# A change to a kernel

A Trainium2 kernel in raw Bass. Each change is traced through the code before it is run; then its result is given, and at the end why.

## The inputs

From the reference program:

~~~python
D_MODEL = 2048
BATCH = 1
SEQ = 256
DEPTH = 2
GRID_W = 64
CTX_LEN = 256
D_MIX = D_MODEL
D_CONV = D_MIX // 4
D_LRU = D_MIX // 4
HEAD_DIM = 128
N_Q_HEADS = (D_MIX // 2) // HEAD_DIM
N_KV_HEADS = 2
GQA_GROUP = N_Q_HEADS // N_KV_HEADS
D_ATTN = N_Q_HEADS * HEAD_DIM
D_KV = N_KV_HEADS * HEAD_DIM
CONV_WIDTH = 31
LRU_CONV_WIDTH = 4
LRU_BLOCKS = 8
LRU_BLOCK = D_LRU // LRU_BLOCKS
LRU_C = 8.0
WINDOW = 128
Q_BLOCK = 128
ROPE_BASE = 10000.0
EPS = 1e-6
OFF_LRU_X = 0
OFF_K = OFF_LRU_X + D_LRU
OFF_V = OFF_K + D_KV
OFF_MEM_END = OFF_V + D_KV
OFF_CONV_GLU = OFF_MEM_END
OFF_CONV_GATE = OFF_CONV_GLU + 2 * D_CONV
OFF_LRU_GATE = OFF_CONV_GATE + D_CONV
OFF_Q = OFF_LRU_GATE + D_LRU
OFF_ATTN_GATE = OFF_Q + D_ATTN
D_IN = OFF_ATTN_GATE + D_ATTN
kernel_name = "hybrid_conv_rglru_swa_prefix_dit"
_drawn_inputs = setup_inputs
def setup_inputs(seed: int = 0) -> dict:
    key = jax.random.key(seed)
    ks = jax.random.split(key, 24)
    f32 = jnp.float32
    def nrm(k, shape, s):
        return jax.random.normal(k, shape, f32) * s
    a0 = jax.random.uniform(ks[20], (DEPTH, 2, D_LRU), f32, 0.9, 0.999)
    return {
        "x": nrm(ks[0], (BATCH, SEQ, D_MODEL), 1.0),
        "c": nrm(ks[1], (BATCH, D_MODEL), 1.0),
        "ctx": nrm(ks[2], (BATCH, CTX_LEN, D_MODEL), 1.0),
        "c_ctx": nrm(ks[3], (D_MODEL,), 1.0),
        "norm_g": 1.0 + nrm(ks[4], (DEPTH, D_MODEL), 0.02),
        "w_ada": nrm(ks[5], (DEPTH, D_MODEL, 3 * D_MODEL), 0.5 * D_MODEL ** -0.5),
        "b_ada": nrm(ks[6], (DEPTH, 3 * D_MODEL), 0.02),
        "w_in": nrm(ks[7], (DEPTH, D_MODEL, D_IN), D_MODEL ** -0.5),
        "dw_w": nrm(ks[8], (DEPTH, CONV_WIDTH, D_CONV), CONV_WIDTH ** -0.5),
        "dw_b": nrm(ks[9], (DEPTH, D_CONV), 0.02),
        "ln_g": 1.0 + nrm(ks[10], (DEPTH, D_CONV), 0.02),
        "ln_b": nrm(ks[11], (DEPTH, D_CONV), 0.02),
        "pw_w": nrm(ks[12], (DEPTH, D_CONV, D_CONV), D_CONV ** -0.5),
        "pw_b": nrm(ks[13], (DEPTH, D_CONV), 0.02),
        "lru_conv_w": nrm(ks[14], (DEPTH, 2, LRU_CONV_WIDTH, D_LRU), LRU_CONV_WIDTH ** -0.5),
        "lru_conv_b": nrm(ks[15], (DEPTH, 2, D_LRU), 0.02),
        "lru_w_r": nrm(ks[16], (DEPTH, 2, LRU_BLOCKS, LRU_BLOCK, LRU_BLOCK), LRU_BLOCK ** -0.5),
        "lru_b_r": nrm(ks[17], (DEPTH, 2, D_LRU), 0.02),
        "lru_w_i": nrm(ks[18], (DEPTH, 2, LRU_BLOCKS, LRU_BLOCK, LRU_BLOCK), LRU_BLOCK ** -0.5),
        "lru_b_i": nrm(ks[19], (DEPTH, 2, D_LRU), 0.02),
        "lru_lam": jnp.log(a0) - jnp.log1p(-a0),
        "attn_sink": nrm(ks[21], (DEPTH, N_Q_HEADS), 1.0),
        "w_out": nrm(ks[22], (DEPTH, D_MIX, D_MODEL), D_MIX ** -0.5),
        "final_g": 1.0 + nrm(ks[23], (D_MODEL,), 0.02),
    }
def setup_inputs(seed=0):
    import zlib
    import numpy as np
    out = dict(_drawn_inputs(seed))
    spreads = {}
    factors = {'ctx': 2.679,
     'norm_g': 8.0,
     'b_ada': 3.052,
     'dw_b': 8.0,
     'ln_g': 8.0,
     'ln_b': 8.0,
     'pw_b': 8.0,
     'lru_conv_b': 5.924,
     'lru_b_r': 8.0,
     'lru_b_i': 8.0,
     'attn_sink': 8.0,
     'final_g': 2.881}
    for name, (base, spread) in spreads.items():
        noise = np.random.default_rng([zlib.crc32(name.encode()), seed]).standard_normal(out[name].shape)
        drawn = base * np.exp(spread * noise) if base else spread * noise
        out[name] = __import__('jax').numpy.asarray(drawn.astype(out[name].dtype))
    for name, factor in factors.items():
        out[name] = (out[name] * factor).astype(out[name].dtype)
    return out
~~~

## The kernel

This version passes the check below. Parts that the changes do not touch are left out, as marked.

~~~python
from contextlib import ExitStack
import numpy as np
import concourse.bass as bass
from concourse import mybir
F32 = mybir.dt.float32
F32R = mybir.dt.float32r
ACT = mybir.ActivationFunctionType
ALU = mybir.AluOpType
AX = mybir.AxisListType
P = 128
D = 2048
DT = D // P
LAT, CTX = 256, 256
TOK = LAT + CTX
LAYERS = 2
HD = 128
HEADS, KV_HEADS, GROUP = 8, 2, 4
SCALE = HD ** -0.5
QB = 128
# ... lines 20 to 24 left out
ADA_KINDS = 3
SHIFT, SCL, GATE = range(3)
# ... lines 27 to 33 left out
BLOCKS = [[("x", t) for t in range(CT)] + first + REST for first in (KV + GLU, GLU + KV)]
NB = len(BLOCKS[0])
B_OUT = NB - DT
B_Q = BLOCKS[0].index(("q", 0))
# ... lines 38 to 40 left out
SIDE = 4
QT = DT // 4
CK = 2
CHUNKS = DT // CK
FRONT = 4
# ... lines 46 to 52 stand in the diff
LRU_TAPS = [[7, 8, 10, 12], [4, 6, 9, 11]]
LRU_MM = [[8, 10, 12, 14], [6, 9, 11, 13]]
LRU_ROOT = [[9, 11, 13, 15], [7, 10, 12, 14]]
LRU_SCAN = [[10, 12, 14, 16], [8, 11, 13, 15]]
CONV_AT = [12, 8]
CONV_TAPS = [[4, 3, 2, 3, 3, 4, 3, 3, 3, 3, 4, 3, 3, 3, 3, 3, 3, 3, 3, 3],
             [1, 1, 2, 0, 6, 7, 6, 5, 1, 2, 3, 2, 1, 3, 2, 4, 4, 1, 2, 3, 3, 3]]
LN_SUM, LN_VAR, LN_ACT = [32, 31], [33, 33], [34, 34]
# ... lines 61 to 68 stand in the diff
KV_SPLIT = 18
SPLIT = (0,)
ROW_GATES = (0,)
ROPE_AT = [{9: 4, 10: 5, 17: 16, 18: 17, 19: 18, 20: 19, 25: 24, 26: 25, 27: 26, 28: 27},
           {13: 12, 14: 13, 17: 16, 18: 17, 19: 18, 20: 19, 25: 24, 26: 25, 27: 26, 28: 27}]
def groups(l):
    if l == 0:
        out, s = {}, 22
        for kv in range(KV_HEADS):
            for ctx in (False, True):
                for qb in range(2):
                    out[s] = (kv, qb, ctx)
                    s += 2
        return out
    return {s: (kv, qb, False) for s, (kv, qb) in zip(LAST_GROUPS, ((0, 0), (0, 1), (1, 0), (1, 1)))}
# ... lines 84 to 128 left out
def stream():
    plan, gates = ada_plan(), gate1_plan()
    s = []
    for g in range(GROUPS):
        first, chunks = ada0(g), [("chunk", c) for c in group_chunks(g)]
# ... lines 134 to 153 left out
class Counts:
# ... lines 155 to 162 left out
    def up(self, name, *key, by=1):
        s = self.sem(name)
        self.n[name] += by
        self.marks[(name, *key)] = self.n[name]
        return s, by
    def at(self, name, *key):
        return self.sem(name), self.known[(name, *key)] if self.known else 1
    def ago(self, name, n=0):
        return self.sem(name), self.n[name] - n
def program(nc, io, known):
    ctx = ExitStack()
    with ctx:
        def sb(name, shape, dt=F32):
            return ctx.enter_context(nc.sbuf_tensor(name, shape, dt))
        def both(name, shape):
            base = nc.sbuf_base
            return sb(name, shape), nc.alloc_sbuf_tensor_at(name + "_r", shape, F32R, offset=base)
        def pb(name, shape):
            return ctx.enter_context(nc.psum_tensor(name, shape, F32))
# ... lines 182 to 189 stand in the diff
        wl = sb("w_lo", [P, 4, DT // 2 * P], F32R)
        T, TR = both("T", [P, 8, TOK])
        glu = sb("glu", [P, CT, 2, PAD + LAT + PAD])
        qreg = sb("qreg", [P, HEADS * TOK])
# ... lines 194 to 196 left out
        tbuf = sb("tbuf", [P, TOK])
        lnr = sb("lnr", [P, TOK])
        cstat = sb("cstat", [P, c_at(DT - 1) + 32])
        adasb = lnr
        small = sb("small", [P, N_SMALL])
        der = sb("der", [P, LAYERS * (2 * 2 * CT + 2 * CT + HEADS)])
        ada = sb("ada", [P, LAYERS, 2, ADA_KINDS * DT])
        A = sb("A", [P, LAYERS, 2, DT])
        st = sb("stats", [P, 6, 4])
# ... lines 206 to 212 left out
        psS = pb("psum_scores", [P, 4, TOK])
# ... lines 214 to 220 left out
        at = {}
# ... lines 222 to 238 left out
        s4n, s4 = cut(LAYERS * 2 * CT), cut(LAYERS * 2 * CT)
        lnhg, lnhb = cut(LAYERS * CT), cut(LAYERS * CT)
        nsink = cut(LAYERS * HEADS)
        C = Counts(nc, ctx, known)
        STREAM = stream()
        where = {s: i for i, s in enumerate(STREAM)}
        PLAN, GATES = ada_plan(), gate1_plan()
        GLOB = LAYERS * NB
        opened = where["w", OPEN[0]]
        beside_ring = [k for b, tiles in SCALE_ON_DVE.items() if b > SCALE_RING for k in tiles]
# ... lines 249 to 255 stand in the diff
            elif item[0] == "chunk":
                SLOT.append(CHUNK_SLOTS[item[1] % 2])
            else:
                SLOT.append(ADA0_SLOTS[n % len(ADA0_SLOTS)])
                n += 1
        def arrived(item):
            i = where[item]
            return C.sem(f"raw{SLOT[i]}"), 16 * SLOT[:i + 1].count(SLOT[i])
        def slot(i):
            if SLOT[i] < NRAW:
                return raw[:, SLOT[i], :]
            if SLOT[i] == GLU_SLOT:
                return glu[:, :, :, :].rearrange("p t s w -> p (t s w)")[:, 0:DT * P]
            if SLOT[i] == KV_SLOT:
# ... lines 270 to 306 left out
        def bank(gb):
            l, b = divmod(gb, NB)
            if 6 <= b < OPEN[l]:
                return psM[:, :]
            return psS[:, b - 2, :] if 2 <= b < OPEN[l] else pB[gb % 2][:, :]
        def k_tile(b, i):
            return (i + CT) % DT if b >= B_OUT else i
        def y_parts(l):
            return slice(0, TOK) if l == 0 else slice(LAT, TOK)
        def y_at(l, b):
            if l == 0:
                return [CT - 1] if b == B_OUT else []
            if b == B_OUT:
                return list(range(CT))
            if l and b in (B_OUT - 3, B_OUT - 2):
                half = (DT - CT) // 2
                return list(range(CT + (b - B_OUT + 3) * half, CT + (b - B_OUT + 4) * half))
            return []
# ... lines 325 to 332 stand in the diff
            return qreg[:, i * DT * P:(i + 1) * DT * P]
        def Yv(l, m):
            return Y[:, m, :] if l == 0 else Y[:, m, LAT:TOK]
        def segs(ap):
            return ap.rearrange("p (s t) -> p s t", t=LAT)
# ... lines 338 to 341 left out
        def final_parts():
            return [(sum(FINAL[:i]), n) for i, n in enumerate(FINAL)]
# ... lines 344 to 355 left out
        def conv_taps(l, b):
# ... lines 357 to 360 left out
            first = sum(plan[:b - CONV_AT[l]])
# ... lines 362 to 374 left out
        def _(sp):
            sp.dma_start(small[:, 0:N_FIRST], io["small"][:, 0:N_FIRST]).then_inc(*C.up("small_in", by=16))
# ... lines 377 to 379 left out
            sp.dma_start(T[:, 5, 0:3 * P], io["exact"]).then_inc(*C.up("exact_in", by=16))
            def gate_weights(l):
                sp.wait_ge(*(C.at("bd_zero", l) if l not in ROW_GATES else used(last_of(BD_SLOT))))
                for g in range(2):
                    for j in range(2):
                        side, part = (64 * (g ^ j), 0) if l in ROW_GATES else (64 * j, g)
                        sp.dma_start(bd[64 * j:64 * j + 64, part, :, side:side + 64],
                                     io["lru_w"][l, g, j]).then_inc(*C.up("bd_in", l, g, j, by=16))
            def residual(m):
                if m < 2:
                    sp.wait_ge(*C.at("att_out", 0, max(groups(0))))
                else:
                    sp.wait_ge(*C.at("evac_dve", B_OUT + m - 2))
                sp.dma_start(T[:, m % 2, :], io["xT"][:, m, :]).then_inc(*C.up(f"xs{m % 2}", m, by=16))
            def turn(l, s):
# ... lines 395 to 398 left out
                sp.wait_ge(*C.at("evac_act", l * NB + b))
                if n >= 2:
                    sp.wait_ge(*C.at("rope", l, *BLOCKS[l][order[n - 2]]))
                elif l:
                    sp.wait_ge(*C.at("ln_n", 0, CT - 1))
                    sp.wait_ge(*C.at("ada_tp", 1, GATE))
                if l == 0:
                    for step, items in PLAN.items():
                        for rows in items:
                            if step < s and rows[2] == DT - 1:
                                sp.wait_ge(*C.at("ada_tp", *rows[:2]))
# ... lines 410 to 415 left out
            for i, item in enumerate(STREAM):
                freed = None
                if SLOT[i] in SLOT[:i]:
                    freed = i - 1 - SLOT[:i][::-1].index(SLOT[i])
                    sp.wait_ge(*used(freed))
# ... lines 421 to 426 left out
                elif item[0] == "chunk":
                    src = io["w_blocks"][0:OPEN[0], :, item[1] * CK * P:(item[1] + 1) * CK * P].rearrange("b p c -> p b c")
                    dst = dst[:, 0:OPEN[0] * CK * P].rearrange("p (b c) -> p b c", b=OPEN[0])
                elif item[0] == "open":
# ... lines 431 to 433 left out
                elif item[0] == "ada0":
                    kind, c, g = item[1:]
                    k0, n = group_k(c)
                    rows, cols, at0 = D // n, n * P, kind * D + k0 * P
                    src = io["w_ada"][0, g * rows:(g + 1) * rows, at0:at0 + cols].rearrange("(j p) c -> p j c", p=P)
                    dst = dst.rearrange("p (j c) -> p j c", c=cols)
                elif item[0] == "pw":
                    src = io["pw"][item[1]]
# ... lines 442 to 451 stand in the diff
                    src = io["w_ada"][l, k * P:(k + 1) * P, kind * D:(kind + 1) * D]
                sp.dma_start(dst, src).then_inc(C.sem(f"raw{SLOT[i]}"), 16)
                if item == ("chunk", 1):
                    sp.dma_start(small[:, N_FIRST:N_SMALL], io["small"][:, N_FIRST:N_SMALL]
                                 ).then_inc(*C.up("later_in", by=16))
                if item == ("w", OPEN[0] + 1):
# ... lines 458 to 471 stand in the diff
        def _(pool):
            nc.gpsimd.memset(cstat[:, :], 0.0).then_inc(*C.up("cstat_zero"))
            nc.gpsimd.memset(eps[:, :], EPS).then_inc(*C.up("eps_set"))
            nc.gpsimd.memset(pick[:, :], 0.0).then_inc(*C.up("pick_zero"))
            pool.wait_ge(*C.at("pick_zero"))
# ... lines 477 to 483 stand in the diff
                        pool.wait_ge(*used(last_of(slot_of_q)))
                if l:
                    pool.wait_ge(*C.at("ada_mm", 1, SCL, DT - 1))
                nc.gpsimd.memset(lrux[:, :, :, :], 0.0).then_inc(*C.up("lrux_zero", l))
# ... lines 488 to 493 stand in the diff
            def ada_mm(l, kind, k):
                pe.wait_ge(*arrived(("ada", l, kind, k)))
                w = raw_of(("ada", l, kind, k))
                if k == 0:
                    pe.wait_ge(*(C.at("ada_out", *before(l, kind)) if (l, kind) != (0, GATE) else C.at("ada0_sum", SHIFT, GROUPS - 1)))
                for j in range(4):
                    last = mm(psA[32 * j:32 * j + 32, :], cstat[:, c_at(k):c_at(k) + 32], w[:, j * TOK:(j + 1) * TOK],
                              start=(k == 0), stop=(k == DT - 1), tile_position=(0, 32 * j))
                last.then_inc(*C.up("ada_mm", l, kind, k))
            def scale_sum():
                pe.wait_ge(*C.at("pick_set"))
                pe.wait_ge(*C.at("scale_acc", DT - 1, 1))
                for i in range(2):
                    for j in range(4):
                        last = mm(psA[32 * j:32 * j + 32, :], pick[:, 32 - i:64 - i], scale_part(i)[:, j * TOK:(j + 1) * TOK],
                                  start=False, stop=(i == 1), tile_position=(0, 32 * j))
                last.then_inc(*C.up("ada_mm", 1, SCL, DT - 1))
            def gate_sum():
                pe.wait_ge(*C.at("ada_out", 1, SCL))
                pe.wait_ge(*C.at("gate_acc", DT - 1))
                for j in range(4):
                    last = mm(psA[32 * j:32 * j + 32, :], ones[:, 0:32], kv[:, j * TOK:(j + 1) * TOK],
                              start=True, stop=True, tile_position=(0, 32 * j))
                last.then_inc(*C.up("ada_mm", 1, GATE, DT - 1))
# ... lines 518 to 520 left out
            def ada_tp(l, kind):
                pe.wait_ge(*C.at("ada_rows", l, kind))
                for j in range(4):
                    last = nc.tensor.transpose(psA[:, j * P:(j + 1) * P], adasb[:, j * P:(j + 1) * P], ident)
                last.then_inc(*C.up("ada_tp", l, kind))
            def ada0_mm(kind, c, g):
# ... lines 527 to 531 left out
                for r in range(4):
                    j = 2 * (4 * g + r) if tiles == CK else 4 * g + r
                    o = c_at(j) - (4 if kind == SHIFT else 0)
                    last = mm(psA[32 * r:32 * r + 32, :], cstat[:, o:o + 32], w[:, r * TOK:(r + 1) * TOK],
                              start=(kind == SCL and g == 0), stop=(kind == SHIFT and g == tiles - 1),
                              tile_position=(0, 32 * r))
                last.then_inc(*C.up("ada0_mm", kind, c, g))
            def ada0_tp(c):
                pe.wait_ge(*C.at("ada0_rows", c))
                for j in range(4):
                    last = nc.tensor.transpose(psA[:, j * P:(j + 1) * P], T[:, 6, j * P:(j + 1) * P], ident)
                last.then_inc(*C.up("ada0_tp", c))
            def rms_mm(l):
                n = TOK if l < LAYERS else LAT
                if l == 0:
                    pe.wait_ge(*C.at("rms_add", l, DT - 1))
                    mm(psS[:, 0, 0:n], ones, T[:, 4, 0:n], start=True, stop=True).then_inc(*C.up("rms_mm", l))
# ... lines 549 to 561 left out
            def mm_group(g):
                step = 0
                tp, steps = beside(g)
                for c, front in [(c, front) for c in group_chunks(g) for front in (True, False)]:
                    u = chunk_unit(c, front)
                    pe.wait_ge(*C.at("lo", u))
                    for i in range(CK):
# ... lines 569 to 571 left out
                        for n, b in enumerate(chunk_blocks(front)):
                            if k == 0 and b == 2:
                                pe.wait_ge(*C.at("rms_std", 0))
                            ps = bank(b)
                            at = (n * CK + i) * P
                            hi, lo = wh[:, u % 4, at:at + P], wl[:, u % 4, at:at + P]
                            mm(ps, hi, hh[:, k, :], start=(k == 0), stop=False)
                            mm(ps, hi, hl[:, k, :], start=False, stop=False)
                            last = mm(ps, lo, hh[:, k, :], start=False, stop=(k == DT - 1))
# ... lines 581 to 589 left out
            def quarter_products(quarter, pair, i, t=slice(0, TOK)):
                k = quarter * QT + i
                u = quarter_unit(quarter, pair)
                for c, b in enumerate((2 * pair, 2 * pair + 1)):
                    ps = bank(NB + b)
                    at = (c * QT + i) * P
                    hi, lo = wh[:, u % 4, at:at + P], wl[:, u % 4, at:at + P]
                    mm(ps[:, t], hi, hh[:, k, t], start=(k == 0 and t.start == 0), stop=False)
                    mm(ps[:, t], hi, hl[:, k, t], start=False, stop=False)
                    last = mm(ps[:, t], lo, hh[:, k, t], start=False, stop=(k == DT - 1))
                if i == QT - 1 and t.stop == TOK:
                    last.then_inc(*C.up("mm", u))
            def mm_first_quarter():
                for pair in range(SIDE // 2):
                    pe.wait_ge(*C.at("lo", quarter_unit(0, pair)))
                for b in range(2):
                    pe.wait_ge(*released(NB + b - 2))
                for s in range(2):
                    for i in range(QT):
                        pe.wait_ge(*C.at("h_lo", 1, i, s))
# ... lines 610 to 613 left out
            def mm_quarter(quarter, pair):
                pe.wait_ge(*C.at("lo", quarter_unit(quarter, pair)))
                for i in range(QT):
                    if pair == 0:
                        pe.wait_ge(*C.at("h_lo", 1, quarter * QT + i, 1))
                    quarter_products(quarter, pair, i)
            def mm_half(gb, j, s=None):
                l, b = divmod(gb, NB)
                n = width(l, b)
                ps = bank(gb)
                u = unit(l, b, j)
                pe.wait_ge(*C.at("lo", u))
                if j == 0 and b == PW_AT + 1:
                    pe.wait_ge(*C.at("pw_out", l, CT - 2))
                elif j == 0 and b >= OPEN[l] and s != 1:
                    pe.wait_ge(*released(gb - 2 if b - 2 >= OPEN[l] else l * NB + b % 2))
                slot = u % 4
                t = y_parts(l) if b >= B_OUT else slice(0, n)
                cols = slice(0, n)
                if s is not None:
                    t = cols = tokens(s)
                if s == 1 and j == 0:
                    pe.wait_ge(*C.at("evac_lat", gb))
                for i in range(DT // 2):
                    at = j * DT // 2 + i
                    k = k_tile(b, at)
# ... lines 640 to 649 stand in the diff
                if s != 0:
                    last.then_inc(*C.up("mm", u))
                elif j:
                    last.then_inc(*C.up("mm_lat", gb))
# ... lines 654 to 658 left out
            def lru_mm(l, t):
# ... lines 660 to 666 left out
                for d in range(2):
                    for j in range(2):
                        if l in ROW_GATES:
                            rows = slice(64 * j, 64 * j + 64)
                            last = mm(psS[:, 2 * d + j, :], bd[rows, 0, d * CT + t, :], lru_x(t, d)[rows, :, :],
                                      start=True, stop=True, tile_position=(64 * j, 0))
                        else:
                            last = mm(psS[:, 2 * d + j, :], bd[:, j, d * CT + t, :], lru_x(t, d), start=True, stop=True)
                last.then_inc(*C.up("lru_mm", l, t))
            def scores(l, s):
# ... lines 677 to 688 left out
                if l in SPLIT:
                    k_hi, k_lo = (x[:, kv * TOK:(kv + 1) * TOK] for x in (kv_hi, kv_lo))
                    first = LAT if isctx else 0
                    for g in range(GROUP):
                        q_hi, q_lo = (TR[:, 4 + i, g * QB:(g + 1) * QB] for i in range(2))
                        ps = psS[:, g, first:TOK]
                        mm(ps, q_hi, k_hi[:, first:TOK], start=True, stop=False)
                        mm(ps, q_hi, k_lo[:, first:TOK], start=False, stop=False)
                        last = mm(ps, q_lo, k_hi[:, first:TOK], start=False, stop=isctx)
                        if not isctx:
                            far = (1 - qb) * QB
                            last = mm(psS[:, g, far:far + QB], rounded[:, 0, :], rounded[:, 1 + qb, :],
                                      start=False, stop=True)
                else:
                    t0 = (LAT if isctx else 0) + qb * QB
                    for g in range(GROUP):
                        qt = q[:, GROUP * kv + g, t0:t0 + QB]
                        if isctx:
                            last = mm(psS[:, g, LAT:TOK], qt, kT[:, kv, LAT:TOK], start=True, stop=True)
                        else:
                            mm(psS[:, g, :], qt, kT[:, kv, :], start=True, stop=False)
                            far = (1 - qb) * QB
                            last = mm(psS[:, g, far:far + QB], rounded[:, 0, :], rounded[:, 1 + qb, :],
# ... lines 712 to 714 left out
            def p_tp(l, s):
                isctx = groups(l)[s][2]
                for g in range(GROUP):
                    pe.wait_ge(*C.at("probs", l, s, g))
                    for kt in range(2 if isctx else 0, 4):
                        last = nc.tensor.transpose(psS[:, g, kt * P:(kt + 1) * P], T[:, g, kt * P:(kt + 1) * P], ident)
                    last.then_inc(*C.up("p_tp", l, s, g))
            def pv(l, s):
                kv, qb, isctx = groups(l)[s]
                if l in SPLIT:
                    pe.wait_ge(*C.at("p_lo", l, s, GROUP - 1))
                    pe.wait_ge(*C.at("kv_lo", l, 1))
                    first = 2 if isctx else 0
                    for kt in range(first, 4):
# ... lines 729 to 732 left out
                        last = mm(psS[:, 0, :], v_lo, TR[:, 4 + kt, :], start=False, stop=(kt == 3))
                else:
                    pe.wait_ge(*C.at("pT", l, s, GROUP - 1))
                    pe.wait_ge(*C.at("v_out", l, KV_HEADS - 1))
                    first = 2 if isctx else 0
                    for kt in range(first, 4):
                        last = mm(psS[:, 0, :], v[:, kt, kv * HD:(kv + 1) * HD], T[:, 4 + kt, :],
# ... lines 740 to 747 left out
            def pw_mm(l, m):
# ... lines 749 to 757 left out
                for k in range(CT):
                    if m == 0:
                        pe.wait_ge(*C.at("ln_y", l, k))
                    last = mm(pw_bank(l, m)[:, 0:n], w[:, m, k, :], Yv(l, k), start=(k == 0), stop=(k == CT - 1))
# ... lines 762 to 778 left out
            for gb in range(GLOB):
# ... lines 780 to 809 left out
                if b and BLOCKS[l][b - 1][0] == "v":
# ... lines 811 to 813 left out
                    for kt in range(4):
                        last = nc.tensor.transpose(psM[:, kt * P:(kt + 1) * P], tbuf[:, kt * P:(kt + 1) * P], ident)
# ... lines 816 to 838 left out
        def _(act):
            fn = nc.scalar.activation
            def hi(u):
                item, cols = source(u)
# ... lines 843 to 873 left out
            def scaled(m):
# ... lines 875 to 884 left out
            def rms_std(l):
# ... lines 886 to 913 left out
            def evac(gb):
# ... lines 915 to 919 left out
                ps = bank(gb)[:, 0:n]
# ... lines 921 to 989 left out
                    act.wait_ge(*C.at("pv", l, max(x for x in groups(l) if x < s)))
# ... lines 991 to 1009 left out
                    act.wait_ge(*C.at("pv", l, max(x for x in groups(l) if x < s)))
# ... lines 1011 to 1021 left out
                    act.wait_ge(*C.at("pv", l, max(x for x in groups(l) if x < s)))
# ... lines 1023 to 1050 left out
            for gb in range(GLOB):
# ... lines 1052 to 1119 left out
                if b == LN_SUM[l]:
                    for t in range(CT):
                        act.wait_ge(*C.at("ln_c", l, t))
                        fn(glu_in(l, t), segs(Yv(l, t)), ACT.Square).then_inc(*C.up("ln_sq", l, t))
# ... lines 1124 to 1136 left out
                for m in range(CT if b == PW_AT else 0):
# ... lines 1138 to 1142 left out
                    fn(glu_in(l, m), segs(pw_bank(l, m)[:, 0:n]), ACT.Identity, scale=0.5, bias=at["pw_b"][:, c:c + 1]
                       ).then_inc(*C.up("pw_out", l, m))
                if b - B_OUT >= 1 and gb != NB - 1:
                    square(l + 1, b - B_OUT - 1)
                if gb == NB - 1:
                    norm_in_halves()
                if l and b != B_OUT:
                    y_hi(l, b)
            act.wait_ge(*C.at("derived"))
            fn(tiny[:, 0, 0:1], eps[:, 0:1], ACT.Sqrt).then_inc(*C.up("root_ahead"))
            square(LAYERS, DT - 1)
            rms_std(LAYERS)
            scaled(DT - 1)
        @block.vector
        def _(dve):
            V = nc.vector
            stt = V.scalar_tensor_tensor
            def y_lo(l, b, tiles=None):
                for k in y_at(l, b) if tiles is None else tiles:
                    dve.wait_ge(*C.at("y_hi", l, k))
                    V.tensor_tensor(hl[:, k, y_parts(l)], Yv(l, k), hh[:, k, y_parts(l)].bitcast(F32), ALU.subtract
                                    ).then_inc(*C.up("y_lo", l, k))
            def lo(u):
                item, cols = source(u)
                n = cols.stop - cols.start
                dve.wait_ge(*C.at("hi", u))
                V.tensor_tensor(wl[:, u % 4, 0:n], raw_of(item)[:, cols], wh[:, u % 4, 0:n].bitcast(F32),
                                ALU.subtract).then_inc(*C.up("lo", u))
            def ada0_out(c):
# ... lines 1172 to 1175 left out
                for kind in (SCL, SHIFT):
                    parts = bass.AP(whole.tensor, whole.offset + (4 if kind == SHIFT else 0),
                                    [whole.ap[0], [1, 2], [P, n], [32, 4]] + halves)
                    V.tensor_reduce(tiny[:, 1 + kind, 0:2 * n].rearrange("p (r q) -> p r q", r=2), parts,
                                    axis=AX.XY if halves else AX.X, op=ALU.add).then_inc(*C.up("ada0_sum", kind, c))
                dve.wait_ge(*C.ago("ada0_sum"))
                for kind in (SCL, SHIFT):
                    at = kind * DT + k
                    for i in range(2):
                        V.tensor_tensor(ada[:, 0, i, at:at + n], tiny[:, 1 + kind, n * i:n * i + n], b_ada[:, 0, at:at + n],
                                        ALU.add).then_inc(*C.up("ada_out", 0, kind, c))
                dve.wait_ge(*C.ago("ada_out"))
                for i in range(2):
                    stt(A[:, 0, i, k:k + n], ada[:, 0, i, SCL * DT + k:SCL * DT + k + n], 1.0,
                        norm_g[:, 0, k:k + n], ALU.add, ALU.mult).then_inc(*C.up("A", 0, i))
                dve.wait_ge(*C.ago("A"))
            def gate_acc(k):
                w, acc = raw_of(("gate", k)), kv[:, :]
                dve.wait_ge(*arrived(("gate", k)))
                if k == 0:
                    V.tensor_scalar(acc, w, cstat[:, c_at(k):c_at(k) + 1], None, ALU.mult).then_inc(*C.up("gate_acc", k))
                else:
                    dve.wait_ge(*C.ago("gate_acc"))
                    stt(acc, w, cstat[:, c_at(k):c_at(k) + 1], acc, ALU.mult, ALU.add).then_inc(*C.up("gate_acc", k))
            def scale_acc(k):
                w = raw_of(("scale", k))
                dve.wait_ge(*arrived(("scale", k)))
                for i in range(2):
                    c = cstat[:, c_at(k) + i:c_at(k) + i + 1]
                    if k == min(min(tiles) for tiles in SCALE_ON_DVE.values()):
                        V.tensor_scalar(scale_part(i), w, c, None, ALU.mult).then_inc(*C.up("scale_acc", k, i))
                    else:
                        dve.wait_ge(*C.ago("scale_acc", 1))
                        stt(scale_part(i), w, c, scale_part(i), ALU.mult, ALU.add).then_inc(*C.up("scale_acc", k, i))
# ... lines 1210 to 1219 left out
            def ada_out(l, kind):
                dve.wait_ge(*C.at("ada_tp", l, kind))
                cols = psA[:, :].rearrange("p (q j r) -> p q j r", q=4, j=4)
# ... lines 1223 to 1243 left out
            def h_lo(l, k):
# ... lines 1245 to 1281 left out
            def rstd(l):
                n = TOK if l < LAYERS else LAT
                dve.wait_ge(*C.at("rms_std", l))
                V.reciprocal(tbuf[:, 0:n], tbuf[:, 0:n]).then_inc(*C.up("rstd", l))
                dve.wait_ge(*C.ago("rstd"))
            def h_chunk(c):
                k = c * CK
                if k:
                    dve.wait_ge(*C.at("h_lo", 0, k - 1, 1))
# ... lines 1291 to 1295 left out
            def h_quarter(quarter):
                for k in range(quarter * QT, (quarter + 1) * QT):
                    dve.wait_ge(*C.at("h_lo", 1, k - 2, 1))
# ... lines 1299 to 1309 left out
            def evac(gb):
# ... lines 1311 to 1313 left out
                ps = bank(gb)[:, 0:n]
                if kind == "a":
# ... lines 1316 to 1318 left out
                    stt(glu_in(l, i), segs(tbuf[:, 0:n]), 1.0, segs(ps), ALU.add, ALU.mult).then_inc(*C.up("evac_dve", gb))
                elif kind == "ag":
                    dve.wait_ge(*C.at("gate_tanh", gb))
                    stt(Yv(l, 8 + i), Yv(l, 8 + i), 1.0, ps, ALU.add, ALU.mult).then_inc(*C.up("evac_dve", gb))
                elif kind in ("lg", "cg"):
                    dve.wait_ge(*C.at("gate_tanh", gb))
                    stt(tbuf[:, 0:n], tbuf[:, 0:n], 1.0, ps, ALU.add, ALU.mult).then_inc(*C.up("gated", gb))
                    dve.wait_ge(*C.ago("gated"))
                    if kind == "lg":
                        stt(Yv(l, 4 + i), tbuf[:, 0:n], 0.5, Yv(l, 4 + i), ALU.mult, ALU.mult
                            ).then_inc(*C.up("evac_dve", gb))
                    else:
                        dve.wait_ge(*C.at("pw_out", l, i))
                        if i == 0:
                            dve.wait_ge(*C.at("pw_mm", l, CT - 1))
                        stt(segs(Yv(l, i)), segs(tbuf[:, 0:n]), 0.5, glu_in(l, i), ALU.mult, ALU.mult
                            ).then_inc(*C.up("evac_dve", gb))
                elif kind == "out":
# ... lines 1337 to 1346 stand in the diff
                        stt(Y[:, i, w], ps[:, w], ada[:, l, s, GATE * DT + i:GATE * DT + i + 1], old, ALU.mult, ALU.add
                            ).then_inc(*C.up("evac_dve", gb))
            def rope(l, b):
                kind, i = BLOCKS[l][b]
                x = rope_of(l, b)
                turned = turned_of(l, b)
                n = list(ROPE_AT[l].values()).index(b)
                dve.wait_ge(*C.at(f"turned{n % 2}", l, kind, i, P - 32))
                V.tensor_tensor(turned, turned, sin, ALU.mult).then_inc(*C.up("rope_t", l, kind, i))
                V.tensor_tensor(x, x, cos, ALU.mult).then_inc(*C.up("rope_c", l, kind, i))
                dve.wait_ge(*C.ago("rope_t"))
                dve.wait_ge(*C.ago("rope_c"))
                V.tensor_tensor(x, x, turned, ALU.add).then_inc(*C.up("rope", l, kind, i))
            def taps(l, t):
                if t == 0:
                    dve.wait_ge(*C.ago("h_lo"))
# ... lines 1363 to 1365 left out
                for k in range(LTAPS):
                    for d in range(2):
# ... lines 1368 to 1374 left out
                        else:
                            dve.wait_ge(*C.ago("taps", 1))
                            stt(out, x, lcw[:, c, k:k + 1], out, ALU.mult, ALU.add).then_inc(*C.up("taps", l, t, d))
            def lru_v(l, t):
                for d in range(2):
                    dve.wait_ge(*C.at("lru_a2", l, t, d))
                    stt(q[:, d, :], q[:, d, :], 1.0, T[:, 4 * d + 1, :], ALU.add, ALU.mult).then_inc(*C.up("lru_v", l, t, d))
# ... lines 1382 to 1385 left out
            def lru_scan(l, t):
                for d in range(2):
                    dve.wait_ge(*C.at("lru_sq", l, t, d))
                    dve.wait_ge(*C.ago("lru_g"))
                    V.tensor_tensor(T[:, 4 * d + 2, :], T[:, 4 * d + 2, :], q[:, d, :], ALU.mult
                                    ).then_inc(*C.up("lru_b", l, t, d))
                dve.wait_ge(*C.ago("lru_b", 1))
# ... lines 1393 to 1395 left out
                dve.wait_ge(*C.ago("lru_b"))
                V.tensor_tensor_scan(r[:, ::-1], T[:, 7, ::-1], T[:, 6, ::-1], 0.0, ALU.mult, ALU.add
                                     ).then_inc(*C.up("lru_scan", l, t))
                dve.wait_ge(*C.ago("lru_scan", 1))
# ... lines 1400 to 1492 left out
            for gb in range(GLOB):
# ... lines 1494 to 1568 left out
                if b == LN_SUM[l]:
                    n = width(l, b)
                    dve.wait_ge(*C.at("ln_sum", l))
                    for t in range(CT):
                        stt(Yv(l, t), psM[:, 0:n], -1.0 / (CT * P), Yv(l, t), ALU.mult, ALU.add).then_inc(*C.up("ln_c", l, t))
                    ln_add(l, "ln_var")
                if b == LN_VAR[l]:
                    n = width(l, b)
                    dve.wait_ge(*C.at("ln_std", l))
                    V.reciprocal(lnr[:, 0:n], lnr[:, 0:n]).then_inc(*C.up("ln_rstd", l))
                    dve.wait_ge(*C.ago("ln_rstd"))
                    for t in range(CT):
                        V.tensor_tensor(Yv(l, t), Yv(l, t), lnr[:, 0:n], ALU.mult).then_inc(*C.up("ln_n", l, t))
                if b == LN_ACT[l]:
                    for t in range(CT):
                        dve.wait_ge(*C.at("ln_z", l, t))
                        stt(segs(Yv(l, t)), glu_in(l, t), 1.0, segs(Yv(l, t)), ALU.add, ALU.mult).then_inc(*C.up("ln_y", l, t))
                if l and b != B_OUT:
                    y_lo(l, b)
                if b > B_OUT and gb != GLOB - 1:
                    rms_add(l + 1, b - B_OUT - 1)
# ... lines 1590 to 1602 stand in the diff
    perm = np.zeros((P, P), np.float32)
    for m in range(P):
        perm[m + 32 if m % 64 < 32 else m - 32, m] = -1.0 if m % 64 < 32 else 1.0
    half = HD // 2
    inv = np.float32(10000.0) ** (-np.arange(0, half, 2, dtype=np.float32) / np.float32(half))
# ... lines 1608 to 1614 left out
def _lay_out(x, c, ctx, c_ctx, norm_g, w_ada, b_ada, w_in, dw_w, dw_b, ln_g, ln_b, pw_w, pw_b, lru_conv_w,
             lru_conv_b, lru_w_r, lru_b_r, lru_w_i, lru_b_i, lru_lam, attn_sink, w_out, final_g):
    def cols(a):
# ... lines 1618 to 1659 left out
~~~

## The check

Each version is built for the chip and then run in the instruction-level simulator with its race detector on. The run must end, and the outputs must be finite and agree with the reference within bounds. A version can fail by a data race, a semaphore race, a deadlock, NaN or inf, wrong values, a read of memory that it has not written, or a refusal by the build. The simulator fills memory that was never written with NaN and refuses most reads of bytes that still belong to an earlier tile. The race detector takes semaphore waits and drains, with what follows from them, as order. Queue order serves between TensorE's matmuls and transposes, except in the row-tile case below; on another engine it does not order a compute instruction's write after an earlier compute instruction's read, whatever the distance. It also counts as data races, when nothing orders them, two engines on one PSUM bank and 32-partition quadrant, reads included; two matmuls from different row tiles of one tiling mode into one bank and quadrant; and two Pool instructions in which different Q7 cores both read or both write the same 16 partitions, the cores being counted from each operand's start partition. A wait on an engine's compute instruction covers its earlier compute instructions. Most reads of SBUF or PSUM bytes last written under another tensor's name are refused, padding included.

## Change 1, to the kernel above

~~~diff
--- before.py
+++ after.py
@@ -46,7 +46,8 @@
 SPAN = (1, 1, 1, 1, 1, 1, 1, 1)
 GROUPS = len(SPAN)
 XPART = 2
-FINAL = (2, 4, 4, 4, 2)
+FINAL = (2, 4, 5, 3, 2)
+ON_POOL = 3
 HALF = DT // 2 * P
 BRIDGE = [14, 4, 6, 8]
 SPLIT_FROM = NB - 2
@@ -61,8 +62,7 @@
 PW_AT = 35
 LAST_GROUPS = [22, 25, 29, 32]
 GATE1_AT = 39
-SCALE_ON_DVE = {36: [4], 37: [5], 42: [6], 43: [7], 44: [8], 45: [9], 46: [10], 47: [11], 48: [12],
-                49: [13], 50: [14], 51: [15]}
+SCALE_ON_DVE = {36: [8], 37: [9], 40: [10], 42: [11], 44: [12], 46: [13], 48: [14], 50: [15]}
 SCALE_RING = 39
 SCALE_SUM = NB - 4
 TP_LAG = [1, 2]
@@ -182,8 +182,8 @@
         NRAW = 3
         GLU_SLOT, Q_SLOTS, KV_SLOT, BD_SLOT = NRAW, (NRAW + 1, NRAW + 2), NRAW + 3, NRAW + 4
         ADA0_SLOTS, CHUNK_SLOTS = (*range(NRAW), GLU_SLOT, KV_SLOT, BD_SLOT), Q_SLOTS
-        parts = sb("h_parts", [P, 2, DT, TOK], F32R)
-        hh, hl = parts[:, 0, :, :], parts[:, 1, :, :]
+        hh = sb("h_hi", [P, DT, TOK], F32R)
+        hl = sb("h_lo", [P, DT, TOK], F32R)
         Y = sb("Y", [P, DT, TOK])
         raw = sb("raw", [P, NRAW, DT * P])
         wh = sb("w_hi", [P, 4, DT // 2 * P], F32R)
@@ -249,7 +249,7 @@
         SLOT, n, ringed = [], 0, 0
         for i, item in enumerate(STREAM):
             if item[0] == "scale" and item[1] in beside_ring:
-                SLOT.append((GLU_SLOT, BD_SLOT)[beside_ring.index(item[1]) % 2])
+                SLOT.append(GLU_SLOT)
             elif i >= opened:
                 SLOT.append(ringed % NRAW)
                 ringed += 1
@@ -325,8 +325,6 @@
         def done_before(l, b):
             last = PLAN.get(b - 1, []) if l == 0 else PLAN[NB] if b == OPEN[l] else []
             return [a[:2] for a in last if a[2] == DT - 1]
-        def apart(l, b):
-            return l == 1 and B_OUT <= b < NB - 1
         def width(l, b):
             return TOK if l == 0 or BLOCKS[l][b][0] in BOTH else LAT
         def scale_part(i):
@@ -442,10 +440,8 @@
                 elif item[0] == "gate":
                     src = io["w_ada"][1, item[1] * P:(item[1] + 1) * P, GATE * D:(GATE + 1) * D]
                 elif item[0] == "scale":
-                    if item[1] == beside_ring[0]:
+                    if beside_ring and item[1] == beside_ring[0]:
                         sp.wait_ge(*C.at("evac_dve", BLOCKS[0].index(("cg", CT - 1))))
-                    elif item[1] == beside_ring[1]:
-                        sp.wait_ge(*C.at("pv", 0, max(groups(0))))
                     src = io["w_ada"][1, item[1] * P:(item[1] + 1) * P, SCL * D:(SCL + 1) * D]
                 else:
                     l, kind, k = item[1:]
@@ -458,14 +454,14 @@
                     gate_weights(0)
                 if head and not head[0]:
                     turn(*head)
-                if item == ("open", 0):
+                if item == ("w", B_OUT + 4):
                     gate_weights(1)
                 if item[0] == "w" and 0 <= item[1] - B_OUT - 2 < DT - 2:
                     residual(item[1] - B_OUT - 2)
                 elif item[0] == "open" and item[1] < 2:
                     residual(DT - 2 + item[1])
-            for m, n in final_parts():
-                sp.wait_ge(*C.at("final", m))
+            for m, n in sorted(final_parts(), key=lambda part: part[0] in (11,)):
+                sp.wait_ge(*C.at("final_pool" if m in [first for first, _ in final_parts()[ON_POOL:]] else "final", m))
                 sp.dma_start(io["out"][:, m:m + n, :], Y[:, m:m + n, 0:LAT]).then_inc(*C.up("stored", by=16))
             sp.wait_ge(*C.ago("stored"))
         @block.gpsimd
@@ -477,7 +473,7 @@
             nc.gpsimd.memset(pick[:, 32:33], 1.0).then_inc(*C.up("pick_set"))
             for l in range(LAYERS):
                 if l:
-                    pool.wait_ge(*C.at("scale_acc", beside_ring[-1 - len(beside_ring) % 2], 1))
+                    pool.wait_ge(*C.at("pv", l - 1, max(groups(l - 1))))
                     nc.gpsimd.memset(bd[:, :, :, :], 0.0).then_inc(*C.up("bd_zero", l))
                 else:
                     for slot_of_q in Q_SLOTS:
@@ -488,6 +484,13 @@
                 if l == 0:
                     pool.wait_ge(*used(last_of(GLU_SLOT)))
                 nc.gpsimd.memset(glu[:, :, :, :], 0.0).then_inc(*C.up("glu_zero", l))
+            pool.wait_ge(*C.at("rstd_copy"))
+            for m, n in final_parts()[ON_POOL:]:
+                for k in range(m, m + n):
+                    pool.wait_ge(*C.at("scaled", k))
+                nc.gpsimd.tensor_tensor(Y[:, m:m + n, 0:LAT], Y[:, m:m + n, LAT:TOK],
+                                        tbuf[:, LAT:TOK].unsqueeze(1).to_broadcast([P, n, LAT]), ALU.mult
+                                        ).then_inc(*C.up("final_pool", m))
         @block.tensor
         def _(pe):
             mm = nc.tensor.matmul
@@ -640,10 +643,6 @@
                     if b == B_OUT:
                         pe.wait_ge(*C.at("y_lo", l, k))
                     hi, lo = wh[:, slot, i * P:(i + 1) * P], wl[:, slot, i * P:(i + 1) * P]
-                    if apart(l, b):
-                        mm(segs(ps), hi, parts[:, :, k, t], start=(at == 0), stop=(at == DT - 1))
-                        last = mm(ps[:, cols], lo, hh[:, k, t], start=False, stop=(at == DT - 1), skip_group_check=True)
-                        continue
                     mm(ps[:, cols], hi, hh[:, k, t], start=(at == 0), stop=False)
                     mm(ps[:, cols], hi, hl[:, k, t], start=False, stop=False)
                     last = mm(ps[:, cols], lo, hh[:, k, t], start=False, stop=(at == DT - 1))
@@ -1337,10 +1336,6 @@
                     dve.wait_ge(*C.at("mm", unit(0, gb, 1)))
                     if l == 0:
                         dve.wait_ge(*C.at(f"xs{i % 2}", i))
-                    if apart(l, b):
-                        stt(Y[:, i, 0:LAT], bank(gb)[:, LAT:TOK], ada[:, l, 0, GATE * DT + i:GATE * DT + i + 1],
-                            Y[:, i, 0:LAT], ALU.mult, ALU.add).then_inc(*C.up("low_part", gb))
-                        dve.wait_ge(*C.ago("low_part"))
                     for s in range(n // LAT):
                         w = slice(s * LAT, (s + 1) * LAT)
                         old = T[:, i % 2, w] if l == 0 else Y[:, i, w]
@@ -1590,13 +1585,16 @@
                 if l == 0:
                     for k in SCALE_ON_DVE.get(b, []):
                         scale_acc(k)
-            rstd(LAYERS)
+            dve.wait_ge(*C.at("rms_std", LAYERS))
+            V.reciprocal(psS[:, 1, 0:LAT], tbuf[:, 0:LAT]).then_inc(*C.up("rstd", LAYERS))
+            dve.wait_ge(*C.ago("rstd"))
+            V.tensor_copy(tbuf[:, LAT:TOK], psS[:, 1, 0:LAT]).then_inc(*C.up("rstd_copy"))
             dve.wait_ge(*C.ago("evac_dve"))
-            for m, n in final_parts():
+            for m, n in final_parts()[:ON_POOL]:
                 for k in range(m, m + n):
                     dve.wait_ge(*C.at("scaled", k))
                 V.tensor_tensor(Y[:, m:m + n, 0:LAT], Y[:, m:m + n, LAT:TOK],
-                                tbuf[:, 0:LAT].unsqueeze(1).to_broadcast([P, n, LAT]), ALU.mult).then_inc(*C.up("final", m))
+                                psS[:, 1, 0:LAT].unsqueeze(1).to_broadcast([P, n, LAT]), ALU.mult).then_inc(*C.up("final", m))
         return dict(C.marks)
 def _tables():
     ident = np.eye(P, dtype=np.float32)
~~~

### Trace

1. The diff, in order.
 - `FINAL` becomes (2,4,5,3,2), and `ON_POOL = 3` is new.
 - `SCALE_ON_DVE` now holds tiles 8..15 at blocks 36, 37, 40, 42, 44, 46, 48, 50.
 - `parts` is split into `hh` and `hl`.
 - Tiles beside the ring use only `GLU_SLOT`.
 - `apart` is removed from its definition, the layer-1 output matmuls and the output evacuation.
 - The sp wait for `beside_ring[1]` goes.
 - `gate_weights(1)` moves to item ("w", B_OUT+4).
 - The final stores are reordered and wait on `final` or `final_pool`.
 - The Pool memset of `bd` for layer 1 waits on `pv` instead of `scale_acc`.
 - Pool gets two final multiplies.
 - The final reciprocal goes to `psS[:, 1, 0:LAT]`, with a copy to `tbuf[:, LAT:TOK]`.

2. `FINAL` sums to 16. The parts are (0,2), (2,4), (6,5), (11,3), (14,2). VectorE runs the first three and Pool the last two, so every tile is written once. The sort key is true only for 11, so stores go 0, 2, 6, 14, 11. `final_pool` is 1 after part 11 and 2 after part 14. The wait for 14 needs 2 and the wait for 11 needs 1, already met. Neither wait can be met by a wrong increment.

3. The scale tiles. `beside_ring` takes blocks above 39, giving tiles 10..15. The first accumulation is at `k == min(min(tiles) ...)` = 8, the tile of block 36, executed first, so `scale_part` is written by `tensor_scalar` before any `stt` reads it. Both halves together are 2·2048 = 4096 columns, all of `qreg`, and block 36 is also where the passing code first wrote them. The trips after that order themselves by `C.ago("scale_acc", 1)`.

4. Do tiles 4..7 still reach the sum? They must become TensorE products from `ada_plan()`, whose body is left out. The printed `ada_mm` serves any k, and `scale_sum` adds the rest with `start=False`. Nothing printed fixes the TensorE share at four tiles, so no fault follows from the visible lines.

5. The reused `GLU_SLOT`. Tile 10 is the first in it, and sp waits `C.at("evac_dve", BLOCKS[0].index(("cg", CT - 1)))`, so the last layer-0 reader of `glu` has finished. Tiles 11..15 each wait `used(freed)` for the tile before. Their spacing is two blocks (40, 42, ... 50), the same spacing as two alternating slots had with one tile per block (42 and 44 in GLU, 43 and 45 in BD). After tile 15, layer 1's `glu` memset follows `pool.wait_ge(*C.at("ada_mm", 1, SCL, DT - 1))`. That increment comes from `scale_sum`, which waits `scale_acc` of tile 15. Reads precede the memset.

6. Could sp block itself? Tile 10 is consumed at block 40, and its load waits for the last "cg" evacuation. If that is block 39, the distance is one block, whereas tile 6 at block 42 had three. A load placed in the stream before a weight that this evacuation needs would hang. The placement in `stream()` is left out. For the two-block spacing, a load for block b already waits on the accumulation in iteration b-2, so it stands late in the stream; whether late enough for a one-block distance is not printed. This stays an open risk.

7. The removed wait on `beside_ring[1]` protected `bd` against tiles loaded into `BD_SLOT`. No beside-ring tile now uses that slot, so its purpose is gone. Pool's `bd` memset waits `C.at("pv", 0, max(groups(0)))`; `groups(0)` runs 22, 24, ... 36, so the key is 36. In layer 0 `lru_mm` reads `bd`, at `LRU_MM[0]` = 14 at the latest, earlier on TensorE. A wait on `pv` covers it.

8. `gate_weights(1)` after weight 44: sp waits `bd_zero` of layer 1, which needs only `pv` of block 36 and Pool's earlier layer-0 work. All of that precedes weight 44, so no cycle appears. Could a layer-0 wait on `bd_in` be met by the layer-1 loads? They follow `bd_zero`, which follows `pv`, which follows `lru_mm(0, ...)`. The increments are ordered behind those waits.

9. The split of `h_parts`: two F32R tensors of 16·512·4 = 32 KiB per partition each replace one of 64 KiB, so the total is unchanged. The printed user `parts[:, :, k, t]` goes with `apart`; `parts` inside `ada0_out` is a local AP.

10. Layer-1 output: `width` is LAT, `t` is LAT:TOK and `cols` is 0:LAT, so all three products give [128, 256] in `ps[:, 0:256]`. `start` is at `at == 0` and `stop` on the last `lo` product. The deleted evacuation read `bank(gb)[:, LAT:TOK]`, now not written by these blocks, and the deleted `low_part` wait ordered only that addition. The remaining `stt` reads `ps[:, 0:LAT]` and the old Y once, so the sum is complete.

11. The final reciprocal. VectorE waits `rms_std` of LAYERS, reads `tbuf[:, 0:LAT]` and writes fp32 to PSUM, which the Trainium skill's PSUM page permits for a 4-byte dtype. `dve.wait_ge(*C.ago("rstd"))` stands before the copy and the multiplies, closing the same-engine read after write. Each multiply takes one PSUM input and one SBUF input, within that page's limit.

12. Is `psS` bank 1 still in use? Layer-1 output blocks use `pB`. The final `rms_mm` precedes `rms_std`, and no printed later TensorE or ScalarE access names bank 1. The `scaled` body is left out. The other engines' earlier use lies behind the `rms_std` wait.

13. `tbuf[:, LAT:TOK]` is written by the copy. Its earlier full-width users, gates and transposes of v among them, came long before the final `rms_std`. The final `rms_std` uses n = LAT. Pool waits `rstd_copy` before reading, and VectorE does not write it again.

14. Pool's multiply has SBUF operands only (`Y`, `tbuf`), starting at partition 0, so each core keeps its own partitions. GpSimd never touches PSUM here, which is why the copy exists. For part 11 it waits `scaled` 11, 12, 13; for part 14, `scaled` 14, 15. Its writes to `Y[:, m, 0:LAT]` overwrite what squares and `scaled` read: squares precede `rms_std`, behind `rstd_copy`, and `scaled(k)` is waited directly. Output evacuations precede `rstd_copy` on VectorE. VectorE's final writes cover tiles 0..10, so the two engines are disjoint.

15. Weighing: every new visible access has a closing wait. The riskiest new access is Pool's final multiply, closed by `pool.wait_ge(*C.at("rstd_copy"))` and the `scaled` waits. The residual doubt is a hang from tile 10's unseen stream position, then the unseen plan for tiles 4..7. The forecast is that it passes.

Verdict before the run: it passes the check (chance of passing: 73 in 100).

### Result

The version passed the check. It also gave the right result on a Trainium2 chip.

## Why change 1 passed

A near version failed with a data race:

~~~text
PsumBankConflict: PSUM bank conflict (core 0): DVE READ(psum_scores) and the earlier Activation READ(psum_scores) both use PSUM bank 5, partitions 0-31, and nothing orders them: the earlier instruction is Activation instruction #799 and engine DVE is only synchronized with Activation instructions through #797.
Prior Instruction I-9334 : ACT Activation wait:S[rstd]>=4 out=[dt.float32@tbuf_set+256:[[512, 128], [1, 256]]] in=[dt.float32@psum_scores_set+512:[[2048, 128], [1, 256]], 0, 1, 0] func=ActivationFunctionType.Copy  update:S[rstd_copy]++1
[cut]
~~~

From that version to this one (the hunks that bear on the fault; 11 others are left out):

~~~diff
--- before.py
+++ after.py
@@ -1162,6 +1153,4 @@
             rms_std(LAYERS)
             scaled(DT - 1)
-            act.wait_ge(*C.at("rstd", LAYERS))
-            fn(tbuf[:, LAT:TOK], psS[:, 1, 0:LAT], ACT.Copy).then_inc(*C.up("rstd_copy"))
         @block.vector
         def _(dve):
@@ -1604,4 +1589,5 @@
             V.reciprocal(psS[:, 1, 0:LAT], tbuf[:, 0:LAT]).then_inc(*C.up("rstd", LAYERS))
             dve.wait_ge(*C.ago("rstd"))
+            V.tensor_copy(tbuf[:, LAT:TOK], psS[:, 1, 0:LAT]).then_inc(*C.up("rstd_copy"))
             dve.wait_ge(*C.ago("evac_dve"))
             for m, n in final_parts()[:ON_POOL]:
~~~

The delicate place is PSUM bank 1 of `psS` at the end. `V.reciprocal(psS[:, 1, 0:LAT], ...)` fills it, three VectorE multiplies read it, and Pool, which the Trainium skill says cannot touch PSUM, needs the same values in SBUF. Here VectorE makes that copy: `V.tensor_copy(tbuf[:, LAT:TOK], psS[:, 1, 0:LAT])`. Every late access to the bank is then on one engine. `dve.wait_ge(*C.ago("rstd"))` closes the read after the reciprocal, and Pool's wait on `rstd_copy` closes its read of `tbuf`.

The near version made the copy on ScalarE: `fn(tbuf[:, LAT:TOK], psS[:, 1, 0:LAT], ACT.Copy)`, after `act.wait_ge(*C.at("rstd", LAYERS))`. Its message names that copy, I-9334, reading `psum_scores_set+512`, as the earlier read. The VectorE read is likely one of the final multiplies, whose printed waits, on `rstd`, `evac_dve` and `scaled`, do not include the copy's `rstd_copy`. VectorE was synchronized through ScalarE #797 and the copy is #799, so two reads of one bank and quadrant stood unordered.

The rule, in the check and the skill's PSUM page alike, is that two engines on one bank and quadrant collide, reads included. The page adds that on trn2 such reads raise an error and mostly return wrong data. The near version on a chip: not run.

The trace in hindsight. The forecast was right. Steps 11 and 12 decided it: the reciprocal is waited for before bank 1 is read, and no printed ScalarE or TensorE access meets that bank afterwards. Step 15 put the greatest risk on Pool's multiply; the near version's failure shows the bank shared by two engines as a real one, which step 12 had tested. The pass settles, for this build and run, step 6's doubt about tile 10 and step 4's about tiles 4 to 7. Steps 4, 6, 12 and 13 leaned on left-out lines: `ada_plan`, `stream`, `scaled`, and the `rms_std` body with earlier `tbuf` users.

To carry over. When a result placed in PSUM gains a second consumer at a kernel's tail, list which engines read that bank and quadrant and find the wait between each pair, reads against reads included. A copy made by the engine that already reads the bank needs no further cross-engine wait for the bank, if the other engines' earlier use lies behind a wait it has passed and every late access to the bank is on that engine.
